# A change to a kernel

A Trainium2 kernel in raw Bass. Each change is traced through the code before it is run; then its result is given, and at the end why.

## The inputs

From the reference program:

~~~python
D_MODEL = 1024
BATCH = 1
SEQ = 512
DEPTH = 2
GRID_W = 64
CTX_LEN = 256
N_MIXERS = 4
EPS = 1e-6
ROPE_THETA = 10000.0
Q_BLOCK = 128
FNET_GROUPS = 8
FNET_GROUP_DIM = D_MODEL // FNET_GROUPS
DIFF_HEAD_DIM = 64
DIFF_HEADS = D_MODEL // (2 * DIFF_HEAD_DIM)
HGRN_EXPAND = 128
HGRN_HEADS = D_MODEL // HGRN_EXPAND
HGRN_HEAD_V = D_MODEL // HGRN_HEADS
HGRN_FORGET_DIM = HGRN_HEADS * HGRN_EXPAND
HGRN_CHUNK = 64
GQA_HEAD_DIM = 128
GQA_Q_HEADS = D_MODEL // GQA_HEAD_DIM
GQA_KV_HEADS = 2
GQA_GROUP = GQA_Q_HEADS // GQA_KV_HEADS
D_FF = -(-8 * D_MODEL // (3 * 256)) * 256
N_FNET_LAYERS = len(range(0, DEPTH, N_MIXERS))
N_DIFF_LAYERS = len(range(1, DEPTH, N_MIXERS))
N_HGRN_LAYERS = len(range(2, DEPTH, N_MIXERS))
N_GQA_LAYERS = len(range(3, DEPTH, N_MIXERS))
DEPTH_2 = 1
N_META = 16
CHUNK = 128
PAD = CHUNK - N_META
D_SSD = 2 * D_MODEL
SSD_HEAD_DIM = 64
H_SSD = D_SSD // SSD_HEAD_DIM
SSD_GROUPS = 4
D_STATE = 128
CONV_K = 4
H_ATT = 16
ATT_HEAD_DIM = 64
def setup_inputs(seed=0):
    out = dict(first_inputs(seed))
    for name, value in second_inputs(seed + 1).items():
        if name != "x":
            out[name + "_2"] = value
    return out
def setup_inputs(seed=0):
    import zlib
    import numpy as np
    out = dict(_drawn_inputs(seed))
    spreads = {}
    factors = {'fnet_b_out': 6.073, 'diff_q_gain': 8.0, 'diff_k_gain': 8.0, 'diff_subln_gain': 4.311}
    for name, (base, spread) in spreads.items():
        noise = np.random.default_rng([zlib.crc32(name.encode()), seed]).standard_normal(out[name].shape)
        drawn = base * np.exp(spread * noise) if base else spread * noise
        out[name] = __import__('jax').numpy.asarray(drawn.astype(out[name].dtype))
    for name, factor in factors.items():
        out[name] = (out[name] * factor).astype(out[name].dtype)
    return out
~~~

## The kernel

This version passes the check below. Parts that the changes do not touch are left out, as marked.

~~~python
from contextlib import ExitStack
import numpy as np
import concourse.bass as bass
from concourse import mybir
F32 = mybir.dt.float32
F32R = mybir.dt.float32r
ALU = mybir.AluOpType
ACT = mybir.ActivationFunctionType
AX = mybir.AxisListType
P = 128
D = 1024
KC = D // P
LAT, CTX, META = 512, 256, 16
NT = LAT // P
ROWS = LAT + CTX
# ... lines 16 to 27 left out
FRONT = 16
# ... lines 29 to 69 left out
BESIDE = [[("za", f), ("q", f + 1), ("k", f + 1), ("v", f + 1)] for f in range(3)] + [[("za", 3), ("gs", 0), ("gs", 1), ("gs", 2)]]
# ... lines 71 to 78 left out
MORE = [("ada", 0, b) for b in range(FRONT, 24)] + [("ada", 1, b) for b in range(24)]
# ... lines 80 to 88 left out
def fifth_bank_uses():
    at = {"B": -16, "x0": -4, "x1": -2, "x2": 0, "x3": 2, "meta": 3, "cb0": 6, "back0": 19, "back1": 22, "back2": 29, "back3": 36}
    return {key: n for n, (_, key) in enumerate(sorted((STEP * g + t, (name, g)) for g in range(SG) for name, t in at.items()))}
# ... lines 92 to 95 left out
def third_bank_uses():
    uses = [(x, 0) for x in QK]
    for f in range(4):
        more = f < 3
        uses += [("pv", 2 * f - 1), ("hs", 2 * f - 1)] if f else []
        uses += [(x, f + 1) for x in QK[:3]] if more else []
        uses += [("pv", 2 * f)] + ([(x, f + 1) for x in QK[3:]] if more else []) + [("hs", 2 * f)]
    uses += [("pv", 7), ("hs", 7)]
    return {key: n for n, key in enumerate(uses)}
def narrow_uses():
    before, n = {}, [0, 0]
    for key in FOX:
        before[key] = tuple(n)
# ... lines 109 to 135 left out
def kernel_body(nc, io, kt_d, dl_d, dc_d, xsave, out):
# ... lines 137 to 140 left out
    SPLIT = [key for key in PLAN if key[0] != "ada"]
    S_OF = {key: n for n, key in enumerate(SPLIT)}
    N_BEFORE, N_ALL = narrow_uses()
    C_OF = third_bank_uses()
# ... lines 145 to 149 left out
    def source(key):
# ... lines 151 to 155 left out
        if kind == "down":
            _, layer, lo, cb = key
# ... lines 158 to 169 left out
    with ExitStack() as ctx:
        here = [ctx]
        def sb(name, shape, dt=F32):
            return here[-1].enter_context(nc.sbuf_tensor(name, shape, dt))
        def sem(name):
            return ctx.enter_context(nc.semaphore(name))
        bank = [ctx.enter_context(nc.psum_tensor(f"bank{i}", [P, 512], F32)) for i in range(4, 8)]
        two = [ctx.enter_context(nc.psum_tensor(f"two{i}", [P, 1024], F32)) for i in range(2)]
        bank = [two[0][:, 0:512], two[0][:, 512:1024], two[1][:, 0:512], two[1][:, 512:1024]] + [b[:, :] for b in bank]
        kt = sb("kt", [P, N_K])
        ident, ones, blk = kt[:, K_ID:K_ID + P], kt[:, K_ONE:K_ONE + P], kt[:, K_BLK:K_BLK + P]
        upper, lower, negm = kt[:, K_UP:K_UP + P], kt[:, K_LOW:K_LOW + P], kt[:, K_NEG:K_NEG + P]
        cosT, sinT = kt[:, K_COS:K_COS + LAT], kt[:, K_SIN:K_SIN + LAT]
        dft64 = [kt[:, K_DFT:K_DFT + DH], kt[:, K_DFT + DH:K_DFT + P]]
        nyq = [kt[:, K_NYQ + 32 * j:K_NYQ + 32 * j + 32] for j in range(2)]
        sel, biasrow = kt[:, K_SEL:K_SEL + 2], kt[:, K_BIAS:K_BIAS + 1]
# ... lines 186 to 212 left out
        xT = sb("xT", [P, KC, ROWS])
# ... lines 214 to 220 left out
        RS = sb("RS", [P, KC, ROWS])
# ... lines 222 to 233 left out
        sq1, rstd1 = gateS[:, :, 0:ROWS], sb("rstd1", [P, ROWS])
# ... lines 235 to 238 left out
        kT = [sb(f"kT{i}", [P, 2, ROWS]) for i in range(2)]
        qT = sb("qT", [P, HEADS, LAT])
        Vd = [sb(f"Vd{i}", [P, 6, 256]) for i in range(2)]
        sq2 = sb("sq2", [P, 2, ROWS])
        phase()
        rstd2 = sb("rstd2", [P, ROWS])
        htmp = sb("htmp", [P, 2, ROWS])
        leave()
        P0 = sb("P0", [P, ROWS])
        Wb = sb("Wb", [P, 2, ROWS])
# ... lines 249 to 251 left out
        h2 = apart("h2", [P, KC, ROWS])
# ... lines 253 to 258 left out
        spare = [xT[:, 2 * i:2 * i + 2, LAT:ROWS] for i in range(4)]
# ... lines 260 to 304 left out
        Hst = kt[:, K_COS:K_COS + 1024].rearrange("p (a n) -> p a n", a=2)
# ... lines 306 to 309 left out
        PTm = kt[:, K_COS:K_COS + 4 * P].rearrange("p (a n) -> p a n", a=4)
# ... lines 311 to 332 left out
        gpost = kt[:, K_COS:K_COS + D]
# ... lines 334 to 362 left out
        dA_free, dB_free, dC_free, p_chain = sem("dA_free"), sem("dB_free"), sem("dC_free"), sem("p_chain")
        a_s, a_max, a_exp, a_w, a_wt, a_wtc, a_sq, a_rs, a_o, ao_hi, ao_lo = (sem(x) for x in (
            "a_s", "a_max", "a_exp", "a_w", "a_wt", "a_wtc", "a_sq", "a_rs", "a_o", "ao_hi", "ao_lo"))
# ... lines 366 to 396 left out
        def banks_read(t):
# ... lines 398 to 403 left out
            if kind == "down":
                _, layer, lo, cb = key
                return [(r_res, (8, 40)[layer] + 8 * [a for a, _ in GROUPS].index(lo) + 2 * cb + 2)]
# ... lines 407 to 417 left out
        def next_part(g, t):
# ... lines 419 to 422 left out
            return S_OF[key], t % 4
        def fifth(name, g):
            return C5_OF[(name, g)]
        def gained(f):
# ... lines 427 to 429 left out
            return {"k0": (t[:, 0, 0:LAT], sq2[:, 0, 0:LAT], kg), "kc": (t[:, :, LAT:ROWS], sq2[:, :, LAT:ROWS], kg),
# ... lines 431 to 433 left out
        def halves(with_ctx):
            return [(0, LAT, 0), (LAT, ROWS, 1)] if with_ctx else [(0, LAT, 0)]
# ... lines 436 to 467 left out
        UNITS = sum(BESIDE, [])
# ... lines 469 to 483 left out
        def _(sp):
# ... lines 485 to 490 left out
            sp.dma_start(kt[:], kt_d).then_inc(s_load, 16)
# ... lines 492 to 553 left out
        def _(pe):
            step = [0]
            def weights(key):
                n = N_OF[key]
                if key[0] != "ada":
                    pe.wait_ge(w_lo, W_OF[key] + 1)
                    return wH[:, S_OF[key] % NS], wL[:, S_OF[key] % NS]
# ... lines 561 to 570 left out
            def tile(s, half, parts, extra, at, spare=None):
# ... lines 572 to 578 left out
                if extra:
                    for i, (w, r, _) in enumerate(parts):
# ... lines 581 to 642 left out
            def keep_busy(n, b):
                for _ in range(n):
                    nc.tensor.matmul(bank[b], ident, kt[:, 0:LAT], start=True, stop=True)
            def norm_sums(i, with_ctx):
                sq, part = (None, (sq1, rstd1), (sq2, rstd2), (sq1, rstd1))[i]
                n = NORM_SQ[i]
                if i == 1:
                    pe.wait_ge(r_res, 6)
                    keep_busy(2, 4)
                    pe.wait_ge(ada_taken, FRONT + 4)
                for k, x in enumerate((part, sq[:, 0], sq[:, 1])):
# ... lines 654 to 660 left out
                    if k == 0 and i == 2:
                        keep_busy(2, 3 * (step[0] % 2))
# ... lines 663 to 683 left out
            def x_turned(kc):
# ... lines 685 to 691 left out
                for i in range(NT):
                    nc.tensor.transpose(bank[kc % 2][:, i * P:(i + 1) * P], xraw[:, i, kc * P:(kc + 1) * P], ident)
                for i in range(2):
                    m = nc.tensor.transpose(bank[2 + kc % 2][:, i * P:(i + 1) * P], xraw[:, 4 + i, kc * P:(kc + 1) * P], ident)
# ... lines 696 to 718 left out
            def turned_columns():
                pe.wait_ge(s_load, 16)
                pe.wait_ge(s_tab, 16 * 13)
                nc.tensor.transpose(bank[4][:, 0:N_A], rowA[:, :], kt[0:N_A, K_ID:K_ID + N_A]).then_inc(s_cols_t, 1)
                nc.tensor.transpose(bank[5][:, 0:N_B], rowB[:, :], kt[0:N_B, K_ID:K_ID + N_B]).then_inc(s_cols_t, 1)
                nc.tensor.transpose(bank[6][:, 0:N_C], rowC[:, :], kt[0:N_C, K_ID:K_ID + N_C]).then_inc(s_cols_t, 1)
            pe.wait_ge(s_zero, 3)
            pe.wait_ge(s_x[1], 32)
            for _ in range(11):
# ... lines 728 to 754 left out
            for kc in range(KC):
                m = nc.tensor.transpose(bank[4][:, kc * META:(kc + 1) * META], mraw[:, kc * P:(kc + 1) * P],
                                        kt[0:META, K_ID:K_ID + META])
# ... lines 758 to 761 left out
            keep_busy(4, 5)
# ... lines 763 to 783 left out
            def norm_sums4():
                n = NORM_SQ[4]
                for k, x in enumerate((rstdb, sqb[:, 0], sqb[:, 1])):
# ... lines 787 to 792 left out
                    if k == 0:
                        keep_busy(2, 3 * (step[0] % 2))
                keep_busy(4, 0)
            def first_unit(layer, extra):
                s = begin(("in", layer, 0))
                w = weights(("in", layer, 0))
                keep_busy(3, 3 * s)
# ... lines 800 to 842 left out
            def narrow_weights(key):
                n = S_OF[key]
# ... lines 845 to 847 left out
            def pair_gemm(f):
                w = narrow_weights(("dk", f))
                for j in (0, None, 1):
                    if j is None:
                        pe.wait_ge(dB_free, 4 * f)
                        for i in range(2):
                            for k in range(3 * KC):
                                kc, x, y = k // 3, *((0, 0), (0, 1), (1, 0))[k % 3]
                                m = nc.tensor.matmul(bank[7][:, CTX * i:CTX * i + CTX], w[y][:, kc, P * i:P * i + P], h2[x][:, kc, LAT:ROWS],
# ... lines 857 to 861 left out
                    pe.wait_ge(dA_free, 4 * f + j)
# ... lines 863 to 872 left out
                for j, b, free, done, n in ((0, 7, dB_free, dB_done, 1), (1, 6, dA_free, dA_done, 2)):
# ... lines 874 to 884 left out
            def values_gemm(f):
                w = narrow_weights(("dv", f))
                for i in range(6):
                    b, free, done, n = ((7, dB_free, dB_done, 2), (6, dA_free, dA_done, 3), (7, dB_free, dB_done, 3))[i // 2]
# ... lines 889 to 899 left out
            def first_pair():
# ... lines 901 to 903 left out
                lat, ctx_rows = slice(0, LAT), slice(LAT, ROWS)
# ... lines 905 to 925 left out
                pe.wait_ge(dA_free, 1)
# ... lines 927 to 939 left out
            def out_part(f, m, to, done):
                w = [x.rearrange("p c n -> p (c n)") for x in narrow_weights(("do", f))]
                for k in range(6):
                    h, x, y = k // 3, *((0, 0), (0, 1), (1, 0))[k % 3]
                    if (f, m, k) == (3, 0, 3):
                        keep_busy(2, 1)
# ... lines 946 to 952 left out
            def out_gemm():
                pe.wait_ge(dA_free, 16)
                pe.wait_ge(dB_free, 16)
                yield
                for f in range(3):
                    for m in range(8):
                        n = 16 + 4 * f + m // 2
                        pe.wait_ge((dA_free, dB_free)[m % 2], n)
                        out_part(f, m, bank[6 + m % 2], (dA_done, dB_done)[m % 2])
                        yield
            def stat(name, f):
                n = C_OF[(name, f)]
                if n:
                    pe.wait_ge(dC_free, n)
                pe.wait_ge(k_sq, 5 * f + QK.index(name) + 1)
                src = gained(f)[name][1]
                if name in ("k0", "k1"):
                    m = nc.tensor.matmul(bank[5], blk, src, start=True, stop=True)
                else:
                    for i in range(2):
                        m = nc.tensor.matmul(bank[5][:, 256 * i:256 * i + 256], blk, src[:, i, :], start=True, stop=True)
                m.then_inc(dC_done, 1)
            def scores(u):
                h, i = u // NT, u % NT
                f, k = h // 2, kT[h // 2 % 2]
                if u:
                    pe.wait_ge(a_exp, 2 * u)
                if u % 8 == 0:
                    pe.wait_ge(k_norm, 5 * f + 2)
                    pe.wait_ge(k_rope, 4 * f + 3)
                elif u % 4 == 0:
                    pe.wait_ge(k_rope, 4 * f + 4)
                for a, b in ((0, LAT), (LAT, ROWS)):
                    for c in range(2):
                        r = slice(DH * c, DH * c + DH)
                        m = nc.tensor.matmul(two[c][:, a:b], qT[r, h, i * P:(i + 1) * P], k[r, h % 2, a:b], start=True, stop=True)
                        if a:
                            m.then_inc(a_s, 1)
            def turn(u, c):
                if c == 0:
                    pe.wait_ge(a_w, u + 1)
                    if u:
                        pe.wait_ge(a_wtd, u)
                else:
                    pe.wait_ge(a_wtc, u + 1)
                for i in range(3):
                    m = nc.tensor.transpose(bank[4][:, i * P:(i + 1) * P], Wb[:, u % 2, (3 * c + i) * P:(3 * c + i + 1) * P], ident)
                m.then_inc(a_wt, 1)
            def head_product(h):
                f = h // 2
                pe.wait_ge(dC_free, C_OF[("pv", h)])
                pe.wait_ge(a_wtc, NT * h + NT)
                pe.wait_ge(a_wtd, NT * h + NT)
                if h % 2 == 0:
                    pe.wait_ge(dA_free, 4 * f + 4)
                    pe.wait_ge(dB_free, 4 * f + 4)
                for k in range(6):
                    m = nc.tensor.matmul(bank[5], Vd[f % 2][:, k, P * (h % 2):P * (h % 2) + P], WT[:, k, :], start=k == 0, stop=k == 5)
                m.then_inc(dC_done, 1)
            def head_stat(h):
                pe.wait_ge(dC_free, C_OF[("hs", h)])
                pe.wait_ge(a_sq, h + 1)
                for i in range(2):
                    m = nc.tensor.matmul(bank[5][:, 256 * i:256 * i + 256], ones, osq[:, i, :], start=True, stop=True)
                m.then_inc(dC_done, 1)
            STAT_AT = {2: "k0", 3: "kc", 4: "k1", 5: "q0", 6: "q1"}
            keep_busy(3, 0)
            pe.wait_ge(n_rstd, 6)
            first_pair()
            scores(0)
            for u in range(4 * HEADS):
                f, x = u // 8, u % 8
                if x == 0:
                    beside = pair_gemm(f + 1) if f < 3 else out_gemm()
                next(beside)
                if x == 1 and f:
                    head_product(2 * f - 1)
                if x == 2 and f:
                    head_stat(2 * f - 1)
                if x == 5:
                    head_product(2 * f)
                if u:
                    turn(u - 1, 0)
                next(beside)
                if f < 3 and x in STAT_AT:
# ... lines 1038 to 1043 stand in the diff
                    scores(u + 1)
            for n in TAIL_PARTS[0]:
                next(beside)
            turn(4 * HEADS - 1, 0)
            for n in TAIL_PARTS[1]:
                next(beside)
            turn(4 * HEADS - 1, 1)
            for n in TAIL_PARTS[2]:
                next(beside)
            head_product(HEADS - 1)
            for n in TAIL_PARTS[3]:
                next(beside)
            head_stat(HEADS - 1)
            for n in TAIL_PARTS[4]:
                next(beside)
            pe.wait_ge(a_exp, 8 * HEADS)
# ... lines 1060 to 1071 stand in the diff
            pe.wait_ge(n_rstd, 9)
            pe.wait_ge(s_small, 16 * 7)
            pe.wait_ge(d_wd, 2)
            bc = wH[:, S_OF[("bc", 0)] % NS], wL[:, S_OF[("bc", 0)] % NS]
            for k in range(3 * KC):
                kc, a, b = k // 3, *((0, 0), (0, 1), (1, 0))[k % 3]
                first, last = k == 0, k == 3 * KC - 1
                if k % 6 == 0:
                    pe.wait_ge(q_lo, 4 * Q_OF[("bc", 0)] + kc // 2 + 1)
                if k % 3 == 0:
                    pe.wait_ge(h_hi, 3 * KC + kc + 1)
                if a:
                    pe.wait_ge(h_ready, 4 * KC + kc + 1)
                nc.tensor.matmul(bank[0][0:48, 0:LO], wd[b][:, kc, :], un[a][:, kc, 0:LO], start=first, stop=last)
                m = nc.tensor.matmul(bank[1][0:48, 0:256], wd[b][:, kc, :], un[a][:, kc, LO:ALL], start=first, stop=last)
                if last:
                    m.then_inc(d_dtT, 1)
                m = nc.tensor.matmul(bank[6][:, 0:LO], bc[b][:, kc, 0:P], un[a][:, kc, 0:LO], start=first, stop=last)
                if last:
                    m.then_inc(nA_done, 1)
                m = nc.tensor.matmul(bank[7][:, 0:256], bc[b][:, kc, 0:P], un[a][:, kc, LO:ALL], start=first, stop=last)
                if last:
                    m.then_inc(nB_done, 1)
            def gemm(key, a=un, pieces=((0, META, ALL, 0, LAT),)):
                s = begin(key)
                w = weights(key)
                for j in range(2):
                    for third, lo, hi, at, width in pieces:
                        o = bank[3 * s + (2 if third else j)]
                        at = width * j if third else at
                        for k in range(3 * KC):
                            kc, x, y = k // 3, *((0, 0), (0, 1), (1, 0))[k % 3]
                            m = nc.tensor.matmul(o[:, at:at + hi - lo], w[y][:, kc, P * j:P * j + P], a[x][:, kc, lo:hi],
                                                 start=k == 0, stop=k == 3 * KC - 1)
                    m.then_inc(tile_done, 1)
            WITH_META = ((0, 0, LO, 0, 0), (1, LO, ALL, 0, 256))
            PLAIN = ((0, 0, LAT, 0, 0),)
            def out_rows(cb, i, chunks):
                w = wH[:, S_OF[("wo", cb)] % NS], wL[:, S_OF[("wo", cb)] % NS]
                for kc in chunks:
                    for x, y in ((0, 0), (0, 1), (1, 0)):
                        m = nc.tensor.matmul(out_tile(cb, i), mg[x][:, kc, P * i:P * i + P], w[y][:, kc, :],
                                             start=kc + x + y == 0, stop=kc == KC - 1 and x == 1)
                return m
            def x_rows(i):
                if i >= 2:
                    pe.wait_ge(o_fin, 2 * i - 2)
                else:
                    pe.wait_ge(o_act, (4, 12)[i])
                for j in range(2):
                    for k in range(4):
                        m = nc.tensor.transpose(turned_x(i, j)[:, k * P:(k + 1) * P], xback[:, 4 * j + k, i * P:(i + 1) * P], ident)
                    m.then_inc(o_xt, 1)
            def scan_unit(key):
                kind, n, (a0, b0) = key[0], S_OF[key], N_BEFORE[key]
                w = wH[:, n % NS], wL[:, n % NS]
                def ready(kc):
                    pe.wait_ge(q_lo, 4 * Q_OF[key] + kc // 2 + 1)
                if kind == "ps":
                    w = [x.rearrange("p c n -> p (c n)").rearrange("p (k m) -> p k m", k=4) for x in w]
                    for t in range(4):
                        free, done, u, b = ((nA_free, nA_done, a0, 6), (nB_free, nB_done, b0, 7))[t % 2]
                        pe.wait_ge(free, u + t // 2)
                        if t == 0:
                            pe.wait_ge(c5_free, fifth("back3", key[1]) + 1)
                        for k in range(12):
                            kc, x, y = k // 3, *((0, 0), (0, 1), (1, 0))[k % 3]
                            if t == 0 and k % 3 == 0:
                                ready(2 * kc)
                            m = nc.tensor.matmul(bank[b], w[y][:, kc, P * t:P * t + P], ys[x][:, kc, :], start=k == 0, stop=k == 11)
                        m.then_inc(done, 1)
                        yield
                    return
                for t in range(4):
                    if key == ("bc", 0) and t < 2:
                        yield
                        continue
                    j, half = t // 2, t % 2 if kind != "z" else t // 2
                    free, done, u, b = ((nA_free, nA_done, a0, 6), (nB_free, nB_done, b0, 7))[half]
                    if kind != "z":
# ... lines 1152 to 1171 left out
            def turn_keys(g):
                pe.wait_ge(c_out, 6 * g + 1)
                fifth_free("B", g)
                for i in range(3):
                    nc.tensor.transpose(bank[5][:, i * P:(i + 1) * P], BT[g % 2][:, META + i * P:META + (i + 1) * P], ident)
                nc.tensor.transpose(bank[5][0:META, 3 * P:4 * P], BT[g % 2][:, 0:META], ident).then_inc(c5_done, 1)
            def turn_inputs(g, j):
                pe.wait_ge(c_out, 6 * g + j + 3)
                fifth_free(f"x{j}", g)
                for k in range(NT):
                    m = nc.tensor.transpose(bank[5][:, k * P:(k + 1) * P], cacc[:, j % 2, META + k * P:META + (k + 1) * P], ident)
                m.then_inc(c5_done, 1)
            def turn_meta(g):
                pe.wait_ge(c_xm, 4 * g + 4)
                fifth_free("meta", g)
                for j in range(4):
                    m = nc.tensor.transpose(bank[5][0:META, j * P:(j + 1) * P], xm[:, j, :], ident)
# ... lines 1189 to 1195 left out
            def segments(n):
# ... lines 1197 to 1201 left out
                for h in range(8):
                    m = nc.tensor.matmul(two[0][:, h * P:(h + 1) * P], lseg[:, h * P:(h + 1) * P], upper, start=True, stop=True)
# ... lines 1204 to 1236 left out
            def back(g, i):
                pe.wait_ge(e_un, 4 * g + i + 1)
                fifth_free(f"back{i}", g)
                for j in range(4):
                    m = nc.tensor.transpose(bank[5][:, j * P:(j + 1) * P], yrow[:, i % 2, j * P:(j + 1) * P], ident)
# ... lines 1242 to 1267 left out
            def narrow(key):
                n, (a0, b0) = S_OF[key], N_BEFORE[key]
# ... lines 1270 to 1330 left out
            def fox_scores(u):
                f, i, h = u // 16, u // 2 % 4, 2 * (u // 8 % 2) + u % 2
                S, q, k = two[u % 2], qA[f % 2], kA[f % 2]
# ... lines 1334 to 1346 left out
            def fox_turn(u):
# ... lines 1348 to 1353 left out
                for j in range(i + 1):
                    nc.tensor.transpose(bank[4][:, j * P:(j + 1) * P], probA[:, u % 2, META + j * P:META + (j + 1) * P], ident)
                nc.tensor.transpose(two[u % 2][0:META, 640:640 + P], probA[:, u % 2, 0:META], ident).then_inc(b_pt, 1)
# ... lines 1357 to 1378 left out
            def scan_start(t):
                if t == 10:
                    pe.wait_ge(d_dtc, 1)
                    for i in range(5):
                        r = slice(META + i * P, META + (i + 1) * P) if i < 4 else slice(0, META)
                        m = nc.tensor.transpose(bank[2][0:r.stop - r.start, 48 * i:48 * i + 48], dtT[:, r], kt[0:48, K_ID:K_ID + 48])
# ... lines 1385 to 1404 left out
            for g, t in scan_times():
# ... lines 1406 to 1416 left out
                if (g, t) == (0, 15):
# ... lines 1418 to 1420 left out
                    keep_busy(2, 6)
                if (g, t) == (4, 11):
                    pe.wait_ge(e_exp, 16)
                    keep_busy(2, 0)
# ... lines 1425 to 1428 left out
            beside = gemms(UNITS)
# ... lines 1430 to 1438 left out
            for n, _ in enumerate(gemms(FOX[-1:])):
# ... lines 1440 to 1476 left out
        def _(act):
# ... lines 1478 to 1521 left out
            def rows_out(g):
# ... lines 1523 to 1525 left out
                nc.scalar.activation(RS[:, g, LAT:ROWS], bank[2 + g % 2][:, 0:CTX], ACT.Copy).then_inc(f_acopy, 1)
            def turned_ctx(kc):
                act.wait_ge(s_xt, kc + 1)
                nc.scalar.activation(xT[:, kc, LAT:ROWS], bank[2 + kc % 2][:, 0:CTX], ACT.Copy).then_inc(s_xctx, 1)
# ... lines 1530 to 1568 left out
            def split_hi(n):
# ... lines 1570 to 1580 left out
                raw, hi, _ = split_block(n)
# ... lines 1582 to 1589 left out
            def split_hi_part(n, r):
# ... lines 1591 to 1593 left out
                raw, hi, _ = split_block(n)
# ... lines 1595 to 1597 left out
            def modulated_hi(i):
# ... lines 1599 to 1601 left out
                end = LAT if i == 3 else ROWS
# ... lines 1603 to 1612 left out
            def squares(i, with_ctx, chunks):
                end = ROWS if with_ctx else LAT
# ... lines 1615 to 1620 left out
            def norm(i, with_ctx):
                rstd = (None, rstd1, rstd2, rstd1)[i]
                squares(i, with_ctx, (6, 7))
                if i == 3:
                    split_hi(S_OF[("in", 1, 1)])
# ... lines 1626 to 1648 left out
            def ffn(layer):
                for lo, hi in GROUPS:
                    for k in range(lo, hi):
# ... lines 1652 to 1664 left out
                        split_hi(S_OF[("in", layer, k)] + NS)
                    for cb in range(4):
# ... lines 1667 to 1670 left out
                        split_hi(S_OF[("down", layer, lo, cb)] + NS)
# ... lines 1672 to 1677 left out
            def split_parts(key, parts):
                for r in parts:
                    split_hi_part(S_OF[key], r)
            def raw_keys(name, f):
                to = gained(f)[name][0]
                done, free, n, b = {"k0": (dA_done, dA_free, 0, 6), "kc": (dB_done, dB_free, 0, 7), "k1": (dA_done, dA_free, 1, 6),
                                    "q0": (dB_done, dB_free, 1, 7), "q1": (dA_done, dA_free, 2, 6)}[name]
# ... lines 1685 to 1691 left out
            def values(f, n):
                if n == 0 and f >= 2:
                    act.wait_ge(dC_done, C_OF[("pv", 2 * f - 3)] + 1)
                act.wait_ge(dB_done, 4 * f + n + 3)
                nc.scalar.activation(Vd[f % 2][:, 4 * n:4 * n + 2, :], halved(bank[7]), ACT.Copy).then_inc(dB_free, 1)
            def root(name, f):
                to = gained(f)[name][1]
                n = C_OF[(name, f)]
                act.wait_ge(dC_done, n + 1)
                nc.scalar.activation(to, bank[5] if name in ("k0", "k1") else halved(bank[5]), ACT.Ln, bias=epsc[:], scale=1.0 / DH).then_inc(dC_free, 1)
                act.wait_ge(dC_free, n + 1)
                nc.scalar.activation(to, to, ACT.Exp, scale=-0.5).then_inc(k_rstd, 1)
            def head_raw(h):
                act.wait_ge(dC_done, C_OF[("pv", h)] + 1)
                if h:
                    act.wait_ge(a_o, h)
                nc.scalar.activation(obuf, halved(bank[5]), ACT.Copy).then_inc(dC_free, 1)
            def head_root(h):
                n = C_OF[("hs", h)]
                act.wait_ge(dC_done, n + 1)
                nc.scalar.activation(osq, halved(bank[5]), ACT.Ln, bias=epsc[:], scale=1.0 / P).then_inc(dC_free, 1)
                act.wait_ge(dC_free, n + 1)
# ... lines 1714 to 1717 left out
            def weights_of(u):
                for c in range(2):
# ... lines 1720 to 1724 left out
                    nc.scalar.activation((P0[:], Wb[:, u % 2, :])[c], two[c][:, 0:ROWS], ACT.Exp, bias=attmx[:, u % 2, c, 0:1],
                                         scale=1.0, accum_out=attmx[:, u % 2, c, 2:3]).then_inc(a_exp, 1)
            def keep_turned(u):
                h, i = u // NT, u % NT
                act.wait_ge(a_wt, 2 * u + 1)
                if i == 0 and h:
                    act.wait_ge(dC_done, C_OF[("pv", h - 1)] + 1)
# ... lines 1732 to 1794 left out
            split_hi(S_OF[("in", 1, 0)])
# ... lines 1796 to 1871 left out
            def decay_exp(n):
# ... lines 1873 to 1876 left out
                nc.scalar.activation(Mt[:].rearrange("p a n -> p (a n)"), two[0][:, :], ACT.Exp).then_inc(e_exp, 1)
# ... lines 1878 to 1983 left out
            def fox_exp(u):
# ... lines 1985 to 1988 left out
                nc.scalar.activation(probA[:, u % 2, 0:n], two[u % 2][:, 0:n], ACT.Exp, bias=amx[:, u % 2:u % 2 + 1],
# ... lines 1990 to 2030 left out
            for u in range(64):
                m, r = u // 4, u % 4
                if r == 0 and m:
                    second_act(UNITS[m - 1])
                if r == 2:
                    first_act(UNITS[m])
# ... lines 2037 to 2040 left out
                split_hi_part(S_OF[UNITS[m]] + 1, r)
                fox_kept(u)
            second_act(("gs", 2))
            split_hi(S_OF[("gs", 3)] + 1)
# ... lines 2045 to 2047 left out
            split_hi(S_OF[("gs", 3)] + 2)
            for cb in range(4):
# ... lines 2050 to 2059 left out
                split_hi(S_OF[("ga", cb)] + NS)
                split_hi(S_OF[("pa", cb)] + NS)
# ... lines 2062 to 2065 left out
            for cb in range(4):
# ... lines 2067 to 2076 left out
                split_hi(S_OF[("wo", cb)] + NS)
        @block.vector
        def _(dve):
# ... lines 2080 to 2109 left out
            def take_ada(i):
                dve.wait_ge(ada_done, i + 1)
                _, layer, b = ("ada", 0, ADA0[i]) if i < FRONT else MORE[i - FRONT]
# ... lines 2113 to 2208 left out
            def split_lo(n):
                if n >= len(SPLIT):
                    return
                if SPLIT[n] in NARROW:
                    for r in range(4):
                        split_lo_part(n, r)
# ... lines 2215 to 2222 left out
            def split_lo_part(n, r):
                dve.wait_ge(q_hi, 14 + 4 * Q_OF[SPLIT[n]] + r + 1)
                raw, hi, lo = (x[:, 2 * r:2 * r + 2, :] for x in split_block(n))
                if SPLIT[n][0] == "ps":
                    c = ROW_SN + 4 * SPLIT[n][1] + r
                    nc.vector.scalar_tensor_tensor(out=lo, in0=raw, scalar=colA[:, c:c + 1], in1=hi.bitcast(F32),
                                                   op0=ALU.mult, op1=ALU.subtract).then_inc(q_lo, 1)
                    return
                nc.vector.tensor_tensor(lo, raw, hi.bitcast(F32), ALU.subtract).then_inc(q_lo, 1)
# ... lines 2232 to 2285 left out
            def mixed(m):
# ... lines 2287 to 2298 left out
                add(x[:, LAT + UC - UL:ROWS], back(eu, UL + 1, UC - 1), g[:, 1:2])
# ... lines 2300 to 2303 left out
                add(x[:, LAT + UC - UL:ROWS], back(ev, VL, VC), g[:, 1:2], r_res)
# ... lines 2305 to 2325 left out
            def ffn(layer):
                end = HID_CTX + CTX if layer == 0 else LAT
                for g, (lo, hi) in enumerate(GROUPS):
                    for k in range(lo, hi):
# ... lines 2330 to 2342 left out
                        split_lo(S_OF[("in", layer, k)] + NS)
                        more_sums(("in", layer, k))
                    for cb in range(4):
# ... lines 2346 to 2348 left out
                        split_lo(S_OF[("down", layer, lo, cb)] + NS)
# ... lines 2350 to 2372 left out
            def maxima(u):
                for c in range(2):
                    dve.wait_ge(a_s, 2 * u + c + 1)
                    nc.vector.tensor_reduce(attmx[:, u % 2, c, 0:1], two[c][:, 0:ROWS], AX.X, ALU.max, negate=True).then_inc(a_max, 1)
# ... lines 2377 to 2383 left out
            def keep_turned(u):
                h, i = u // NT, u % NT
                dve.wait_ge(a_wt, 2 * u + 2)
                if i == 0 and h:
                    dve.wait_ge(dC_done, C_OF[("pv", h - 1)] + 1)
# ... lines 2389 to 2393 left out
            def values(f):
                dve.wait_ge(dA_done, 4 * f + 4)
                if f >= 2:
                    dve.wait_ge(dC_done, C_OF[("pv", 2 * f - 3)] + 1)
                nc.vector.tensor_copy(Vd[f % 2][:, 2:4, :], halved(bank[6])).then_inc(dA_free, 1)
            def split_parts(key, parts):
                for r in parts:
                    split_lo_part(S_OF[key], r)
# ... lines 2402 to 2411 left out
            def add_out(f, m):
# ... lines 2413 to 2416 left out
                i.then_inc((dA_free, dB_free)[m % 2] if f < 3 else r_res, 1)
            def adds():
                yield
                for f in range(3):
                    for m in range(8):
                        if f and m == 0:
                            dve.wait_ge(dB_free, 16 + 4 * f)
# ... lines 2424 to 2479 left out
            split_lo(S_OF[("in", 1, 0)])
            for m in range(8):
                if m == 0:
                    dve.wait_ge(dB_free, 28)
                add_out(3, m)
                if m == 7:
                    split_lo(S_OF[("in", 1, 1)])
# ... lines 2487 to 2638 left out
                        dve.wait_ge(b_s, 16 * (f - 1))
                    keys_dve(f, 0)
            def second_dve(key):
                kind, f = key
                b0 = N_BEFORE[key][1]
                if kind == "q":
                    dve.wait_ge(nB_done, b0 + 1)
                    if f >= 2:
                        dve.wait_ge(b_s, 16 * (f - 1))
                    link(nc.vector.tensor_scalar(qA[f % 2][0:DH, 2, :], bank[7][0:DH, :], 0.125, None, ALU.mult))
                    nc.vector.tensor_scalar(qA[f % 2][0:DH, 3, :], bank[7][DH:P, :], 0.125, None, ALU.mult).then_inc(nB_free, 1)
                elif kind == "k":
                    dve.wait_ge(nB_done, b0 + 2)
                    keys_dve(f, 1)
                elif kind == "v":
                    dve.wait_ge(nB_done, b0 + 1)
                    if f >= 2:
                        dve.wait_ge(b_o, 16 * (f - 1))
                    nc.vector.tensor_copy(vA[f % 2][:, 2:4, :], bank[7].rearrange("p (a n) -> p a n", a=2)).then_inc(nB_free, 1)
                elif kind == "gs":
                    dve.wait_ge(nB_free, b0 + 1)
                    nc.vector.tensor_tensor(acc[:, 2 * f + 1, :], acc[:, 2 * f + 1, :], gsn[:, 1, :], ALU.mult).then_inc(m_gs, 1)
                    dve.wait_ge(z_att, 5 + f)
                    nc.vector.tensor_tensor(acc[:, 2 * f, :], acc[:, 2 * f, :], gsn[:, 0, :], ALU.mult).then_inc(m_gs, 1)
            def fox_max(u):
                i = u // 2 % 4
                n = META + (i + 1) * P
                dve.wait_ge(b_s, u + 1)
                link(nc.vector.tensor_tensor(two[u % 2][:, n - P:n], two[u % 2][:, n - P:n], negm, ALU.add))
                link.wait()
                nc.vector.tensor_reduce(amx[:, u % 2:u % 2 + 1], two[u % 2][:, 0:n], AX.X, ALU.max, negate=True).then_inc(b_max, 1)
            def fox_norm(u):
                n = META + (u // 2 % 4 + 1) * P
                dve.wait_ge(b_exp, u + 1)
                link(nc.vector.reciprocal(asum[:, u % 2, 1:2], asum[:, u % 2, 0:1]))
                link.wait()
                nc.vector.tensor_scalar(probA[:, u % 2, 0:n], probA[:, u % 2, 0:n], asum[:, u % 2, 1:2], None, ALU.mult).then_inc(b_norm, 1)
            def fox_kept(u):
                dve.wait_ge(b_pt, u + 1)
                if u >= 4:
                    dve.wait_ge(b_o, u - 3)
                else:
                    dve.wait_ge(b_one, 7)
                nc.vector.tensor_copy(PTm[0:META, u % 4, :], two[u % 2][0:META, 640:640 + P]).then_inc(b_ptd, 1)
            def fox_gate(v):
                f, p = v // 2, v % 2
                dve.wait_ge(b_o, 8 * v + 8)
                if v:
                    dve.wait_ge(b_yhi, v)
                if p == 0:
                    dve.wait_ge(z_att, f + 1)
                else:
                    dve.wait_ge(nB_free, n_after(("za", f))[1])
                nc.vector.tensor_tensor(yA, bank[5], zA[:, p, :], ALU.mult).then_inc(b_y, 1)
            def fox_lo(v):
                dve.wait_ge(b_yhi, v + 1)
                nc.vector.tensor_tensor(ya[1][:, v, :], yA, ya[0][:, v, :].bitcast(F32), ALU.subtract).then_inc(b_ylo, 1)
            for g, t in scan_times():
                part = next_part(g, t)
                if part is not None:
                    split_lo_part(*part)
                for q, o in groups_at(g, t):
                    scan_lo(q, o)
                if (g, t) == (3, 11):
                    second_dve(("q", 0))
                if (g, t) == (3, 23):
                    first_dve(("k", 0))
                if (g, t) == (3, 27):
                    second_dve(("k", 0))
                if (g, t) == (4, 7):
                    second_dve(("v", 0))
            fox_max(0)
            fox_norm(0)
            for u in range(64):
                m, r = u // 4, u % 4
                if r == 0 and m:
                    second_dve(UNITS[m - 1])
                if r == 2:
                    first_dve(UNITS[m])
                if u < 63:
# ... lines 2719 to 2728 stand in the diff
            split_lo(S_OF[("gs", 3)] + 1)
            fox_gate(7)
            fox_lo(7)
            second_dve(("gs", 3))
            split_lo(S_OF[("gs", 3)] + 2)
            for cb in range(4):
                t = T_OF[("pa", cb)]
                dve.wait_ge(m_gate, cb + 1)
                split_lo(S_OF[("ga", cb)] + NS)
                for j in range(2):
                    dve.wait_ge(tile_done, 2 * t + 1 + j)
                    link(nc.vector.tensor_tensor(gab[:, j, :], gab[:, j, :], bank[3 * (t % 2) + j], ALU.mult))
                link.wait()
                nc.vector.tensor_tensor(gab[:], gab[:], acc[:, 2 * cb:2 * cb + 2, :], ALU.add).then_inc(m_full, 1)
                dve.wait_ge(m_hi, cb + 1)
                nc.vector.tensor_tensor(mg[1][:, 2 * cb:2 * cb + 2, :], gab[:], mg[0][:, 2 * cb:2 * cb + 2, :].bitcast(F32), ALU.subtract).then_inc(m_mix, 1)
                split_lo(S_OF[("pa", cb)] + NS)
            dve.wait_ge(o_post, 16)
            def gained_rows(cb, i):
                dve.wait_ge(o_ss, 4 * cb + (i | 1 if cb in (1, 2) else i) + 1)
                nc.vector.tensor_tensor(orow[:, i, 256 * cb:256 * cb + 256], out_tile(cb, i), gpost[:, 256 * cb:256 * cb + 256], ALU.mult).then_inc(o_act, 1)
            for cb in range(3):
                for i in range(NT):
                    gained_rows(cb, i)
                split_lo(S_OF[("wo", cb)] + NS)
            link(nc.vector.tensor_tensor(opre[:], oss[:, 0, :], oss[:, 1, :], ALU.add))
            link.wait()
            link(nc.vector.tensor_tensor(opre[:], opre[:], oss[:, 2, :], ALU.add))
            link.wait()
            nc.vector.tensor_scalar(opre[:], opre[:], 1.0 / D, EPS, ALU.mult, ALU.add).then_inc(o_act, 1)
            for i in range(NT):
                gained_rows(3, i)
                dve.wait_ge(o_act, 13 + i + 1)
                dve.wait_ge(o_rs, i + 1)
                for j in range(2):
                    dve.wait_ge(o_xt, 2 * i + j + 1)
                    r = orow[:, i, 512 * j:512 * j + 512]
                    nc.vector.scalar_tensor_tensor(out=r, in0=r, scalar=ors[:, i:i + 1], in1=turned_x(i, j), op0=ALU.mult, op1=ALU.add).then_inc(o_fin, 1)
        @block.gpsimd
        def _(pool):
            link = Chain(pool, p_chain)
            squared = [0, 0]
            nc.gpsimd.memset(condz[:], 0.0).then_inc(s_zero, 1)
            nc.gpsimd.memset(w64raw[:], 0.0).then_inc(s_zero, 1)
            for cb in range(1, 4):
                n = N_OF[("fnet", cb)]
                w = slot(n)
                pool.wait_ge(w_sum, 2 * cb)
                pool.wait_ge(ring_ready[slot_of(n)], arrived(n))
                pool.wait_ge(w_lo, max(cb - 1, 1))
                nc.gpsimd.tensor_tensor(wsum[:, cb % 2], w[:, 0:4], w[:, 4:8], ALU.add).then_inc(w_sum, 1)
                pool.wait_ge(w_sum, 2 * cb + 1)
                nc.gpsimd.tensor_tensor(w[:, 4:8], w[:, 0:4], w[:, 4:8], ALU.subtract).then_inc(w_sum, 1)
            def square_sums(i, total, sq):
                for kc in range(1, 6):
                    pool.wait_ge(n_sq, NORM_SQ[i] + kc + 1)
                    pool.wait_ge(n_used, NORM_SQ[i] + kc - 1)
                    nc.gpsimd.tensor_tensor(total, total, sq[:, kc % 2], ALU.add).then_inc(n_used, 1)
            square_sums(1, rstd1[:], sq1)
            square_sums(2, rstd2[:], sq2)
            def key_squares(name, f):
                t, to, _ = gained(f)[name]
                free, n = {"k0": (dA_free, 0), "kc": (dB_free, 0), "k1": (dA_free, 1), "q0": (dB_free, 1), "q1": (dA_free, 2)}[name]
                pool.wait_ge(free, 4 * f + n + 1)
                if f:
                    pool.wait_ge(k_norm, 5 * (f - 1) + QK.index(name) + 1)
                else:
                    pool.wait_ge(h_ready, 3 * KC)
                nc.gpsimd.tensor_tensor(to, t, t, ALU.mult).then_inc(k_sq, 1)
                squared[0] += 1
            def head_squares(h):
                pool.wait_ge(dC_free, C_OF[("pv", h)] + 1)
                if h:
                    pool.wait_ge(a_o, h)
                nc.gpsimd.tensor_tensor(osq, obuf, obuf, ALU.mult).then_inc(a_sq, 1)
                squared[1] += 1
            def rope(name, f):
                t = halved(gained(f)[name][0]) if name[0] == "k" else gained(f)[name][0]
                pool.wait_ge(k_norm, 5 * f + QK.index(name) + 1)
                pool.wait_ge(k_sq, squared[0])
# ... lines 2809 to 2872 left out
            for g in range(SG):
                hs = slice(8 * g, 8 * g + 8)
                def decays(i):
# ... lines 2876 to 2880 left out
                    nc.gpsimd.tensor_tensor(lseg[:, 0:8 * P].rearrange("p (h s) -> p h s", h=8), wide(adt[:, i, hs], P, P),
# ... lines 2882 to 2890 left out
                nc.gpsimd.tensor_tensor(heads(xdt[0:META, 0, :]), heads(x[0:META, 4, :]), wide(dtv[0:META, 4, hs], META, 64), ALU.mult) \
# ... lines 2892 to 2895 left out
                for i in range(NT):
# ... lines 2897 to 2901 left out
                    nc.gpsimd.tensor_tensor(heads(xdt[:, (i + 1) % 2, :]), heads(x[:, i, :]), wide(dtv[:, i, hs], P, 64), ALU.mult) \
# ... lines 2903 to 2910 left out
                    nc.gpsimd.tensor_tensor(heads(x[:, i, :]), heads(x[:, i, :]), wide(dskip[:, hs], P, 64), ALU.mult).then_inc(p_xd, 1)
# ... lines 2912 to 2926 left out
            nc.gpsimd.memset(kt[:, K_COS:K_COS + 4 * P], 0.0).then_inc(b_one, 1)
# ... lines 2928 to 2957 left out
~~~

## The check

Each version is built for the chip and then run in the instruction-level simulator with its race detector on. The run must end, and the outputs must be finite and agree with the reference within bounds. A version can fail by a data race, a semaphore race, a deadlock, NaN or inf, wrong values, a read of memory that it has not written, or a refusal by the build. The simulator fills memory that was never written with NaN and refuses most reads of bytes that still belong to an earlier tile.

## Change 1, to the kernel above

~~~diff
--- before.py
+++ after.py
@@ -1038,6 +1038,9 @@
                     stat(STAT_AT[x], f + 1)
                 if x == 7:
                     head_stat(2 * f)
+                if f == 3 and x in (0, 2):
+                    for _ in range(4):
+                        nc.tensor.matmul(two[0][:, ROWS:1024], ident, kt[:, 0:256], start=True, stop=True)
                 if u:
                     turn(u - 1, 1)
                 if u + 1 < 4 * HEADS:
@@ -1060,12 +1063,12 @@
             pe.wait_ge(dC_free, C_OF[("hs", 7)] + 1)
             pe.wait_ge(a_wtc, 4 * HEADS)
             pe.wait_ge(a_wtd, 4 * HEADS)
-            pe.wait_ge(dA_free, 28)
-            pe.wait_ge(dB_free, 28)
             for m in range(8):
                 if m >= 6:
                     pe.wait_ge(r_res, 32 + m - 5)
                 out_part(3, m, bank[m % 6], dD_done)
+            pe.wait_ge(dA_free, 28)
+            pe.wait_ge(dB_free, 28)
             norm_sums(3, False)
             ffn(1)
             norm_sums4()
@@ -2719,10 +2722,10 @@
                     fox_max(u + 1)
                 if u % 8 == 1 and u > 8:
                     fox_gate(u // 8 - 1)
+                split_lo_part(S_OF[UNITS[m]] + 1, r)
                 if u < 63:
                     fox_norm(u + 1)
                 fox_kept(u)
-                split_lo_part(S_OF[UNITS[m]] + 1, r)
                 if u % 8 == 1 and u > 8:
                     fox_lo(u // 8 - 1)
             second_dve(("gs", 2))
~~~

### Trace

1. The diff, hunk by hunk.
   - PE head loop: at f == 3, x 0 and 2 (u = 24 and 26), four matmuls write `two[0][:, ROWS:1024]`, columns 768 to 1023. They read `ident` and `kt[:, 0:256]` and carry no wait and no increment.
   - PE tail: `pe.wait_ge(dA_free, 28)` and `pe.wait_ge(dB_free, 28)` move from before to after the eight `out_part(3, m, ...)` calls, just before `norm_sums(3, False)`.
   - DVE fox loop: `split_lo_part(S_OF[UNITS[m]] + 1, r)` moves from after `fox_kept(u)` to before `fox_norm(u + 1)`. It touches `q_hi` and `q_lo`.

2. Hunk 1, operands. The output is 256 fp32, 1 KiB. `bank[1]` is `two[0][:, 512:1024]`, so the write lies in the upper half of bank 1 and crosses no bank edge. `keep_busy` already uses `ident` with `kt[:, 0:LAT]`, so the operand types are legal. The start flag clears written-bits for all of bank 1. The scores are single start/stop matmuls, so no open accumulation is lost there.

3. Hunk 1, who else uses bank 1? `scores(u)` writes `two[0][:, 0:512]` in bank 0 and `two[0][:, 512:768]` in bank 1, then increments `a_s`. DVE `maxima(u)` reads `two[0][:, 0:ROWS]` after `a_s >= 2u+1`. ACT `weights_of(u)` reads `two[0][:, 0:ROWS]` in its Exp and increments `a_exp`. Both readers enter bank 1 at columns 512 to 767. The bytes are disjoint from the new writes, but the bank and all four quadrants are the same.

4. Does the hardware mind disjoint columns? The Trainium skill, on PSUM, states that a TensorE write and a VectorE or ScalarE read of one bank and quadrant at once raise a collision even at disjoint columns. It says to guard by bank and quadrant, not by address. An ordering is therefore needed.

5. Trip u = 24. At the end of trip 23, `scores(24)` waits `a_exp >= 48`, meaning Exp of unit 23 is finished, then fills `two`. Trip 24 then issues:
   - `next(beside)`, which waits `dA_free` and `dB_free` at 16;
   - `turn(23, 0)`, which waits `a_w >= 24` and `a_wtd >= 23`;
   - a second `next(beside)`, giving `out_part(0, 0, ...)` under `dA_free >= 16`;
   - the four new matmuls.

   The wait that covers unit 24's Exp is `a_exp >= 50`, inside `scores(25)`, and it comes afterwards. `turn(23, 1)` waits `a_wtc >= 24`, also afterwards.

6. Could an earlier wait imply that the reads are over? `a_w >= 24` concerns unit 23's weights. Depending on DVE's unprinted order, it may follow `maxima(24)`, but it says nothing of ACT's Exp of unit 24. `dA_free` at 16 is `values(3)`, work of the previous pair. The waits inside `out_part` are left out; they concern weights and head outputs. No printed wait before the matmuls names `a_exp` at 49 or more, so Exp of unit 24 on `two[0]` can be running while PE writes bank 1.

7. Trip u = 26 adds `head_stat(5)`, waiting `dC_free` and `a_sq >= 6`, and `dA_free >= 18` through the generator. `head_raw(5)` on ACT could sit either side of Exp 26; that order is not printed. Trip 24 has no such help, so the finding does not need this trip.

8. Hunk 2. Do the parts touch banks 6 or 7 before the moved waits? `bank[m % 6]` gives 0 to 5, then 0 and 1. Banks 0 to 3 are covered by `a_exp >= 64`, bank 4 by `a_wtc` and `a_wtd`, bank 5 by `dC_free`, and reuse at m = 6 by `r_res >= 33`. The 28-waits still precede `norm_sums(3, False)`. DVE's `add_out` for f < 3 raises both counts to 28, and PE has issued those parts before this loop, so no cycle forms.

9. Hunk 3. Can DVE block for ever on `q_hi`? ACT's `split_hi_part` precedes its `fox_kept(u)`, with four unprinted lines before it. If those are Exp of u+1 and the gate's high half, they need `fox_max(u + 1)` and `fox_gate`, both still ahead of the moved call on DVE. `fox_norm(u + 1)` only feeds the turn of u+1. `split_lo_part` keeps its own `q_hi` wait and its call order, so `q_lo` counts are unchanged.

10. Hunks 2 and 3 hold on the printed lines. The first fault expected is the unguarded PE write to bank 1 at u = 24 beside ACT's Exp read, and possibly DVE's maximum read. Nothing printed orders it, so a PSUM bank conflict is the forecast. The residual doubt is an ordering through unprinted lines, or a detector that compares bytes only.

Verdict before the run: it fails with a data race (chance of passing: 23 in 100).

### Result

The version failed with a data race.

~~~text
PsumBankConflict: PSUM bank conflict (core 0): PE WRITE(two0) and the earlier DVE READ(two0) both use PSUM bank 5, partitions 0-31, and nothing orders them: the earlier instruction is DVE instruction #994 and engine PE is only synchronized with DVE instructions through #993.
Prior Instruction I-20533 : DVE TensorReduce wait:S[a_s]>=49 out=[dt.float32@attmx_set:[[16, 128], [1, 1]]] in=[dt.float32@two0_set:[[1024, 128], [1, 768]]] op=AluOpType.max axis=AxisListType.X negate=True  update:S[a_max]++1
Current Instruction I-6642 :  PE Matmult out=[dt.float32@two0_set+768:[[1024, 128], [1, 256]]] in=[dt.float32@kt_set:[[2048, 128], [1, 256]], dt.float32@kt_set:[[2048, 128], [1, 128]]] start_tensor_calc=True stop_tensor_calc=True tile_size=(128, 128) tile_position=(0, 0) 
Prior Instruction Traceback:
  File 
~~~

## Trying a fix

Steps 3 to 6 found this fault. DVE #994, waiting `a_s` >= 49, is the `maxima(24)` read of `two[0]`; the PE write at `two0_set+768` is the filler. PE is synchronized only through #993, and both accesses use the message's bank 5, `bank[1]` in the code. Trip 26 has the same slip and needs the same guard.

~~~diff
--- before.py
+++ after.py
@@ -1039,9 +1039,10 @@
                 if x == 7:
                     head_stat(2 * f)
+                if u:
+                    turn(u - 1, 1)
                 if f == 3 and x in (0, 2):
+                    pe.wait_ge(a_exp, 2 * u + 2)
                     for _ in range(4):
                         nc.tensor.matmul(two[0][:, ROWS:1024], ident, kt[:, 0:256], start=True, stop=True)
-                if u:
-                    turn(u - 1, 1)
                 if u + 1 < 4 * HEADS:
                     scores(u + 1)
~~~

The new wait, 50 at u = 24 and 54 at u = 26, is the one with which `scores(u + 1)` opens, and the matmuls now stand directly before that call. It covers the Exp reads and, likely through their wait on `a_max`, the maxima, as it already does for the scores. It adds no new way to deadlock and changes no count. The remaining risk is a second fault in the moved tail waits or the moved `split_lo_part`, whose surroundings are partly left out. Chance of passing: 85 in 100.

The patched version passed the check.

The run confirms that the added order removes the reported conflict at u = 24 and that none is left at u = 26, where no message had shown one; the patched version was not run on a chip. The patch cures the fault and keeps the rest of the change. A wait for `2 * u + 1` after the `turn` would cover the Exp of `two[0]`, and its maximum if that Exp waits on `a_max`; the extra count is the Exp of `two[1]`. That smaller wait was not run. What it gives up is the filler's overlap with the Exps. The path through `a_max` was guessed at left-out lines.

## Why change 1 failed

The deciding rule, bank and quadrant rather than address, comes from the message and the Trainium skill's PSUM page. Before the change, PE's only writes to these banks in the head loop were the scores, and the `a_exp` wait that opens `scores(u)` kept them behind the readers. By that page an overlap on the chip raises `PSUM_COLLISION` and mostly spoils the read; not run.

The trace in hindsight. The forecast was right, and steps 3 to 6 decided it.

Step 6 put ACT's Exp first and left DVE open: `a_w >= 24` "may follow `maxima(24)`". The message closes that: this wait does not order `maxima(24)`. Step 10's doubt about a detector comparing bytes only is closed as well. Step 9 leaned on unprinted ACT lines. The patched version still holds the moved waits and the moved `split_lo_part`, so together with the guarded filler those pass the check; no run tested either hunk alone.

To carry over. When a matmul is added into unused columns of a PSUM tile, find every VectorE or ScalarE read or write of the same 2 KiB bank and quadrants, and see that a wait, direct or through other engines, orders each one before or after the matmul, even where no byte overlaps.
